# A change to a kernel

A Trainium2 kernel in Tile. Each change is traced through the code before it is run; then its result is given, and at the end why.

## The inputs

From the reference program:

~~~python
D_MODEL = 1024
BATCH = 1
SEQ = 512
DEPTH = 1
CONV_CH = 512
CONV_WIDTH = 31
N_HEADS = 8
N_KV_HEADS = 2
HEAD_DIM = 64
WINDOW = 128
ATTN_BLOCK = 128
N_GROUPS = 4
EXPERTS_PER_GROUP = 8
N_EXPERTS = N_GROUPS * EXPERTS_PER_GROUP
EXPERT_TOP_K = 2
D_FF_EXPERT = 512
MOE_BLOCK = 128
NORM_EPS = 1e-6
Q_DIM = N_HEADS * HEAD_DIM
KV_DIM = N_KV_HEADS * HEAD_DIM
IN_COLS = 2 * CONV_CH + Q_DIM + 2 * KV_DIM + 2 * D_MODEL
GDN_HEADS = 4
GDN_HEAD_DIM = 128
GDN_WIDTH = GDN_HEADS * GDN_HEAD_DIM
GDN_CONV = 4
GDN_CHUNK = 64
NSA_HEADS = 8
NSA_KV_GROUPS = 2
NSA_GROUP_HEADS = NSA_HEADS // NSA_KV_GROUPS
NSA_HEAD_DIM = 64
NSA_WIDTH = NSA_HEADS * NSA_HEAD_DIM
NSA_KV_WIDTH = NSA_KV_GROUPS * NSA_HEAD_DIM
CMP_BLOCK = 32
CMP_STRIDE = 16
CMP_HIDDEN = 128
SEL_BLOCK = 64
SEL_COUNT = 16
WINDOW_2 = 512
Q_BLOCK = 128
ROPE_THETA = 500000.0
ROPE_DIM = NSA_HEAD_DIM // 4
FORCED_SCORE = 1000.0
NEG_INF = -1e30
FFN_HIDDEN = -(-8 * D_MODEL // (3 * 256)) * 256
def setup_inputs(seed=0):
    out = dict(first_inputs(seed))
    for name, value in second_inputs(seed + 1).items():
        if name != "x":
            out[name + "_2"] = value
    return out
def setup_inputs(seed=0):
    import zlib
    import numpy as np
    out = dict(_drawn_inputs(seed))
    spreads = {}
    factors = {'g_mix': 3.058,
     'ln_conv_b': 3.007,
     'sinks': 4.038,
     'b_group': 8.911,
     'b_expert': 3.918,
     'mix_norm_gain_2': 4.753,
     'gdn_out_norm_gain_2': 7.884,
     'cmp_pos_k_2': 64.0,
     'cmp_pos_v_2': 64.0,
     'ffn_norm_gain_2': 13.988,
     'b_dw': 3.466}
    for name, (base, spread) in spreads.items():
        noise = np.random.default_rng([zlib.crc32(name.encode()), seed]).standard_normal(out[name].shape)
        drawn = base * np.exp(spread * noise) if base else spread * noise
        out[name] = jnp.asarray(drawn.astype(out[name].dtype))
    for name, factor in factors.items():
        out[name] = (out[name] * factor).astype(out[name].dtype)
    return out
~~~

## The kernel

This version passes the check below. Parts that the changes do not touch are left out, as marked.

~~~python
from collections import deque
import numpy as np
import concourse.bass as bass
import concourse.tile as tile
from concourse import mybir
F32 = mybir.dt.float32
F32R = mybir.dt.float32r
BF16 = mybir.dt.bfloat16
AF = mybir.ActivationFunctionType
ALU = mybir.AluOpType
AX = mybir.AxisListType
PSUM = bass.MemoryType.PSUM
P = 128
S = 512
D = 1024
NT = S // P
KD = D // P
EPS = 1e-6
NEG = -1e30
def _constants():
    c = {}
    k = np.arange(P)
# ... lines 23 to 40 left out
    same = (k[:, None] // 64) == (k[None, :] // 64)
# ... lines 42 to 70 left out
    for half in range(2):
# ... lines 72 to 76 left out
_CONST = _constants()
_CORDER = ["ident", "before", "slots", "desc", "swa_bias",
           "ones4", "sel4", "cum", "same", "lev", "dup", "rot", "gmask", "nmask", "cmask", "cvis", "cos", "sin"]
_COFF = {}
# ... lines 81 to 84 left out
_NC = _o
_PV = {}
# ... lines 87 to 91 left out
_RV = {}
# ... lines 93 to 101 left out
    def cols(a):
        return np.ascontiguousarray(a.reshape(-1, P).T)
# ... lines 104 to 131 left out
class Net:
    def __init__(self, tc, I, O, dbg=None):
        self.tc, self.nc, self.I, self.O = tc, tc.nc, I, O
        self.dbg = dbg or {}
        self.n = 0
        self.flip = 0
        self.in_b = False
        self.wflip = 0
        self.bg = deque()
        self.plan, self.ready, self.begun, self.timers, self.look = deque(), deque(), deque(), [], 2
    def nm(self, s):
        self.n += 1
        return f"{s}_{self.n}"
    def tap(self, name, ap):
        if name in self.dbg:
            self.nc.sync.dma_start(out=self.dbg[name], in_=ap)
    def ps(self):
        return self.psp.tile([P, 512], F32, tag="ps", name=self.nm("ps"))
    def ck(self, shape, dt=F32):
        return self.ckp.tile(shape, dt, tag="ck", name=self.nm("ck"))
    def small(self, shape, tag, dt=F32, bufs=None):
        return self.smp.tile(shape, dt, tag=tag, name=self.nm(tag), bufs=bufs)
    def split(self, src, K):
        nc = self.nc
        w = self.ck([P, 2, 8, P], F32R)
        wh, wl = w[:, 0], w[:, 1]
        h, l = wh[:, :K], wl[:, :K]
        if len(src.shape) == 4:
            h = h.rearrange("p k (g d) -> p k g d", g=src.shape[2])
            l = l.rearrange("p k (g d) -> p k g d", g=src.shape[2])
        nc.scalar.activation(out=h, in_=src, func=AF.Copy)
        self.wsub(l, src, h)
        return wh, wl
    def split_pair(self, srcs):
        nc = self.nc
        w = self.ck([P, 2, 8, P], F32R)
        wh, wl = w[:, 0], w[:, 1]
        for g, src in enumerate(srcs):
            d = slice(g * 64, (g + 1) * 64)
            nc.scalar.activation(out=wh[:, :, d], in_=src, func=AF.Copy)
            self.wsub(wl[:, :, d], src, wh[:, :, d])
        return wh, wl
    def wsub(self, out, src, h):
        self.wflip = (self.wflip + 1) % 3
        e = self.nc.gpsimd if self.wflip != 0 else self.nc.vector
        e.tensor_tensor(out=out, in0=src, in1=h.bitcast(F32), op=ALU.subtract)
    def cols(self, wv, c0, n, cw=256, load=None):
        box = {}
        load = load or self.chunk
        def tile_(i):
            per = cw // P
            if i % per == 0:
                box["w"] = load(wv, c0 + i * P, min(cw, (n - i) * P))
            j = i % per
            return self.split(box["w"][:, :, j * P:(j + 1) * P], wv.shape[1])
        return [lambda i=i: tile_(i) for i in range(n)]
    def qcols(self, wv, c0):
        box = {}
        def tile_(r):
            if r == 0:
                box["w"] = [self.chunk(wv, c0), self.chunk(wv, c0 + 256)]
            return self.split_pair([w[:, :, r * 64:(r + 1) * 64] for w in box["w"]])
        return [lambda r=r: tile_(r) for r in range(4)]
    def rows4(self, wv, c0, cw):
        t = self.ck([P, 4, cw])
        for g in range(2):
            self.nc.sync.dma_start(out=t[g * 64:(g + 1) * 64], in_=wv.v[g, :, :, c0:c0 + cw])
        return t
    def fill_w(self):
        while self.plan and len(self.ready) < 1 + self.look:
            self.ready.append(self.plan.popleft()())
    def next_w(self):
        self.fill_w()
        return self.ready.popleft()
    def after(self, n, fn):
        self.timers.append([n, fn])
    def tick(self):
        due = []
        for t in self.timers:
            t[0] -= 1
        while True:
            i = next((i for i, t in enumerate(self.timers) if t[0] <= 0), None)
            if i is None:
                return
            self.timers.pop(i)[1]()
    def settle(self):
        while self.timers:
            self.timers.pop(0)[1]()
    def proj(self):
        if self.begun:
            return self.begun.popleft()
        w = self.next_w()
        p = self.ps()
        self.mm3(p[:w[0].shape[-1]], *w, self.xh, self.xl, KD)
        return p
    def begin(self, n):
        ws = [self.next_w() for _ in range(n)]
        ps = [self.ps() for _ in range(n)]
        def half(i):
            c = slice(i * 256, i * 256 + 256)
            for w, p in zip(ws, ps):
                self.mm3(p[:w[0].shape[-1], c], *w, self.xh, self.xl, KD, cols=c)
        def finish():
            half(1)
            self.begun.extend(ps)
        half(0)
        return finish
    def branch(self, ah, al):
        w = self.next_w()
        p = self.ps()
        self.mm3(p, *w, ah, al, 4)
        return p
    def mm3(self, ps, wh, wl, xh, xl, K, cols=slice(None)):
        mm = self.nc.tensor.matmul
        part = cols != slice(None)
        for k in range(K):
            mm(ps, wh[:, k], xh[:, k, cols], start=k == 0, stop=False, skip_group_check=part)
            mm(ps, wh[:, k], xl[:, k, cols], start=False, stop=False, skip_group_check=part)
            mm(ps, wl[:, k], xh[:, k, cols], start=False, stop=k == K - 1, skip_group_check=part)
    def hilo(self, src, h, l, scale=None, bias_engine=None):
        nc = self.nc
        if scale is None:
            nc.scalar.activation(out=h, in_=src, func=AF.Copy)
            nc.vector.tensor_tensor(out=l, in0=src, in1=h.bitcast(F32), op=ALU.subtract)
        else:
            nc.scalar.activation(out=h, in_=src, func=AF.Copy, scale=scale)
            nc.vector.scalar_tensor_tensor(out=l, in0=src, scalar=scale, in1=h.bitcast(F32),
                                           op0=ALU.mult, op1=ALU.subtract)
    def evac(self, out, in_):
        self.flip ^= 1
        if self.flip:
            self.nc.scalar.activation(out=out, in_=in_, func=AF.Copy)
        else:
            self.nc.vector.tensor_copy(out=out, in_=in_)
    def sumsq(self, x, scratch):
        ss = self.small([P, 1], "ss", bufs=4)
        self.nc.scalar.activation(out=scratch, in_=x, func=AF.Square, accum_out=ss)
        return ss
    def inv_rms(self, ss, width=D, r=None):
        v = self.small(list(ss.shape), "v%d" % ss.shape[-1], bufs=4)
        self.nc.vector.tensor_scalar(out=v, in0=ss, scalar1=1.0 / width, scalar2=EPS, op0=ALU.mult, op1=ALU.add)
        if r is None:
            r = self.small(list(ss.shape), "r%d" % ss.shape[-1], bufs=4)
        return self.rsqrt(v, r)
    def new_x(self):
        h = [self.ck([P, 4, 512], F32R) for _ in range(2)]
        l = [self.ck([P, 4, 512], F32R) for _ in range(2)]
        self.xh, self.xl = Seg(h), Seg(l)
    def turn(self, xs, t):
        for c in range(2):
            pt = self.ps()
            for k in range(4):
                kk = c * 4 + k
                self.nc.tensor.transpose(pt[:, k * P:(k + 1) * P], xs[:, kk * P:(kk + 1) * P], self.ident)
            ts = slice(t * P, (t + 1) * P)
            self.hilo(pt.rearrange("p (k q) -> p k q", k=4), self.xh.t[c][:, :, ts], self.xl.t[c][:, :, ts])
    def rows_of(self, n):
        t = self.ck([P, 2, D])
        self.nc.sync.dma_start(out=t, in_=self.I[n].rearrange("o (a d) -> o a d", a=2).to_broadcast([P, 2, D]))
        return t
    def rsqrt(self, v, r):
        nc = self.nc
        t = self.small(list(v.shape), "nt%d" % v.shape[-1])
        nc.scalar.activation(out=r, in_=v, func=AF.Sqrt)
        nc.vector.reciprocal(out=r, in_=r)
        nc.vector.tensor_tensor(out=t, in0=r, in1=r, op=ALU.mult)
        nc.vector.tensor_tensor(out=t, in0=t, in1=v, op=ALU.mult)
        nc.vector.tensor_scalar(out=t, in0=t, scalar1=-0.5, scalar2=1.5, op0=ALU.mult, op1=ALU.add)
        nc.vector.tensor_tensor(out=r, in0=r, in1=t, op=ALU.mult)
        return r
    def masks(self):
# ... lines 303 to 307 left out
        for i, n in enumerate(("gmask", "nmask")):
            self.c[n] = self.cp.tile([P, P], BF16, name="c_" + n)
            nc.gpsimd.tensor_copy(out=self.c[n], in_=t[:, i * P:(i + 1) * P])
        self.c["ident"] = self.cp.tile([P, P], BF16, name="identb")
        nc.gpsimd.tensor_copy(out=self.c["ident"], in_=self.ident)
        cm = self.cp.tile([P, 160], F32, name="cmask")
        nc.gpsimd.tensor_copy(out=cm, in_=t[:, 2 * P:])
        self.c["cmask"], self.c["cvis"] = cm[:, :128], cm[:, 128:160]
    def pv(self, n):
        o, w = _PV[n]
        return self.pvt[:, o:o + w]
    def rv(self, n):
        o, w = _RV[n]
        return self.rvt[:, o:o + w]
    def cst(self, n):
        o, w = _COFF[n]
        return self.I["cst"][:, o:o + w]
    def run(self):
        tc, nc, I = self.tc, self.nc, self.I
        from contextlib import ExitStack
        with ExitStack() as es:
            self.es = es
            self.cp = es.enter_context(tc.tile_pool(name="const", bufs=1))
            self.ckp = es.enter_context(tc.tile_pool(name="ck", bufs=19))
            self.psp = es.enter_context(tc.tile_pool(name="psum", bufs=8, space=PSUM))
            self.h = self.cp.tile([P, NT, D], F32, name="h")
            self.ident = self.cp.tile([P, P], F32, name="ident")
# ... lines 335 to 340 left out
            self.ones = self.cp.tile([P, P], F32, name="ones")
            nc.gpsimd.memset(self.ones, 1.0)
            self.eps = self.cp.tile([P, 1], F32, name="eps")
            nc.gpsimd.memset(self.eps, EPS)
            with tc.tile_pool(name="small_a", bufs=3) as self.smp:
                self.phase_a()
            with tc.tile_pool(name="small_r", bufs=1) as self.smp:
                self.moe_route()
            with tc.tile_pool(name="small_m", bufs=2) as self.smp:
                self.moe()
            self.tap("h2", self.h)
            with tc.tile_pool(name="const_b", bufs=1) as self.cbp, tc.tile_pool(name="small_b", bufs=2) as self.smp:
                self.phase_b()
            with tc.tile_pool(name="small_f", bufs=3) as self.smp:
                self.ffn()
    def more_loads(self):
        tc, nc, I = self.tc, self.nc, self.I
        rows = I["rows_a"].rearrange("o (a d) -> o a d", a=2)
        for t in range(2, NT):
            nc.sync.dma_start(out=self.h[:, t], in_=I["x"][t * P:(t + 1) * P])
        self.pvt = self.cp.tile([P, _pv_n], F32, name="pvt")
        nc.sync.dma_start(out=self.pvt, in_=I["pv"])
        self.rvt = self.cp.tile([P, _rv_n], F32, name="rvt")
        nc.sync.dma_start(out=self.rvt, in_=I["rv"].to_broadcast([P, _rv_n]))
        self.route_c = self.cp.tile([P, 128 + 64 + 32], F32, name="route_c")
        nc.sync.dma_start(out=self.route_c, in_=I["cst"][:, _COFF["before"][0]:_COFF["before"][0] + 224])
        self.router = self.cp.tile([P, 8, 36], F32, name="router")
# ... lines 368 to 373 left out
    def later(self, fn):
        self.bg.append(fn)
    def pump(self, n=10 ** 9):
        while self.bg and n > 0:
            self.bg.popleft()()
            n -= 1
    def chunk(self, wv, c0, cw=256):
        t = self.ck([P, wv.shape[1], cw])
        self.nc.sync.dma_start(out=t, in_=wv[:, :, c0:c0 + cw])
        return t
    def phase_a(self):
        nc, I = self.nc, self.I
# ... lines 386 to 398 left out
        for t2 in range(2):
# ... lines 400 to 418 left out
        for r_ in range(4):
# ... lines 420 to 429 left out
        def conv_gate(c):
            sgs[c] = self.gate_tile()
        def tap(c, o):
            def go():
                if o == 0:
                    nc.vector.tensor_scalar(out=y[:, c], in0=v[:, c], scalar1=wdw[:, c, 30:31],
                                            scalar2=self.pv("b_dw")[:, c:c + 1], op0=ALU.mult, op1=ALU.add)
                else:
                    nc.vector.scalar_tensor_tensor(out=y[:, c, o:], in0=v[:, c, :512 - o], scalar=wdw[:, c, 30 - o:31 - o],
                                                   in1=y[:, c, o:], op0=ALU.mult, op1=ALU.add)
            return go
        def conv_a(c):
            pa = self.proj()
            nc.vector.tensor_tensor(out=v[:, c], in0=pa, in1=sgs.pop(c), op=ALU.mult)
            for o in range(31):
                self.later(tap(c, o))
# ... lines 446 to 483 left out
    def gate_tile(self):
        pg = self.proj()
        sg = self.small([P, 512], "sg", bufs=6)
        self.nc.scalar.activation(out=sg, in_=pg, func=AF.Sigmoid)
        return sg
    def swa(self, q, kv, fill):
        nc, I = self.nc, self.I
        mm = nc.tensor.matmul
        kT = kv[:, 0]
        V = kv[:, 2].rearrange("p (t c) -> p t c", t=NT)
# ... lines 494 to 497 left out
        po = {}
        def scores(qb, r2):
            nk = 128 if qb == 0 else 256
            k0 = max(qb - 1, 0) * P
# ... lines 502 to 525 left out
        def values(qb, r2, s):
# ... lines 527 to 530 left out
            for b in range(nb):
# ... lines 532 to 534 left out
                PT = self.small([P, 512], "PT", bufs=2)
# ... lines 536 to 558 left out
    def conv_norm(self, y):
# ... lines 560 to 575 left out
        nc.scalar.activation(out=rs, in_=pvv, func=AF.Sqrt, scale=1.0 / 512, bias=self.eps)
        nc.vector.reciprocal(out=rs, in_=rs)
        yh = self.ck([P, 4, 512], F32R)
        yl = self.ck([P, 4, 512], F32R)
        for c in range(4):
            nc.vector.tensor_tensor(out=y[:, c], in0=y[:, c], in1=rs, op=ALU.mult)
            nc.scalar.activation(out=y[:, c], in_=y[:, c], func=AF.Silu, scale=self.pv("ln_conv_g")[:, c:c + 1],
                                 bias=self.pv("ln_conv_b")[:, c:c + 1])
            self.hilo(y[:, c], yh[:, c], yl[:, c])
# ... lines 585 to 587 left out
        nc, I = self.nc, self.I
        def gu(i):
            for n in ("w_gate", "w_up"):
                for kk in range(2):
                    for e in (2 * i, 2 * i + 1):
                        yield (n, e, kk), I[n][e].rearrange("(p k) f -> p k f", p=P)[:, kk * 4:kk * 4 + 4]
        def dn(i):
            for jj in range(2):
                for e in (2 * i, 2 * i + 1):
                    yield ("w_down", e, jj), I["w_down"][e].rearrange("(p j) f -> p j f", p=P)[:, jj * 2:jj * 2 + 2]
# ... lines 598 to 604 left out
    def prefetch(self, upto):
        while self.loaded < upto:
            if next(self.loads, "end") == "end":
                break
    def start_moe(self):
        self.xnh = [self.ck([P, 2, 8, P], F32R) for _ in range(2)]
        self.xnl = [self.ck([P, 2, 8, P], F32R) for _ in range(2)]
        self.lg = self.cp.tile([P, NT, 36], F32, name="lg")
        self.tk = {}
    def tokens(self, t):
        nc = self.nc
        if t % 2 == 0:
            self.tk[t // 2] = {"x": self.ck([P, 2, 8, P]), "xT": self.ck([P, 2, 8, P]), "ss": self.small([P, 2], "ss2"),
                               "r": self.cp.tile([P, 2], F32, name=self.nm("rt"))}
        k = self.tk[t // 2]
        x = k["x"][:, t % 2]
        nc.scalar.activation(out=k["xT"][:, t % 2].rearrange("p k q -> p (k q)"), in_=self.h[:, t], func=AF.Square,
                             accum_out=k["ss"][:, t % 2:t % 2 + 1])
        nc.vector.tensor_tensor(out=x.rearrange("p k q -> p q k"), in0=self.h[:, t].rearrange("p (q k) -> p q k", k=8),
                                in1=self.rows[:, 1].rearrange("p (q k) -> p q k", k=8), op=ALU.mult)
    def logits(self, t):
        nc = self.nc
# ... lines 627 to 631 left out
        if t % 2 == 1:
            self.inv_rms(kk["ss"], r=kk["r"])
        for c in range(2):
            pt = self.ps()
# ... lines 636 to 638 left out
            if c:
                nc.scalar.activation(out=o, in_=i, func=AF.Copy)
            else:
                nc.vector.tensor_copy(out=o, in_=i)
        pl = self.ps()
        for k in range(KD):
            mm(pl[:36, :P], self.router[:, k], xT[:, k], start=k == 0, stop=k == KD - 1)
        lT = self.small([36, P], "lT", bufs=2)
        nc.vector.tensor_copy(out=lT, in_=pl[:36, :P])
# ... lines 648 to 654 left out
        for u in range(2):
            x, r, xh = kk["x"][:, u], kk["r"][:, u:u + 1], self.xnh[t // 2][:, u]
            nc.scalar.activation(out=x, in_=x, func=AF.Copy, scale=r)
            nc.scalar.activation(out=xh, in_=x, func=AF.Copy)
            nc.gpsimd.tensor_tensor(out=self.xnl[t // 2][:, u], in0=x, in1=xh.bitcast(F32), op=ALU.subtract)
    def moe_route(self):
        nc, I = self.nc, self.I
        mm = nc.tensor.matmul
        tt, ts_ = nc.vector.tensor_tensor, nc.vector.tensor_scalar
        U = self.route_c[:, 0:128]
        slots = self.route_c[:, 128:192]
        desc = self.route_c[:, 192:224]
        self.route(self.lg, U, slots, desc)
    def moe(self):
        D_prev = None
        quad = {}
        self.gather(0, quad)
        for i in range(16):
            self.prefetch(12 * i + 8 + 8)
            hm = self.gate_up(i, quad[i // 2])
            if i % 2 == 0:
                self.gather_back(i // 2, quad)
                if i < 14:
                    self.gather(i // 2 + 1, quad)
            if D_prev is not None:
                self.down(i - 1, D_prev, quad[(i - 1) // 2])
                if i % 2 == 0:
                    self.combine(quad.pop((i - 1) // 2), [0, 1])
            D_prev = hm
        self.combine(quad[7], [0])
        self.start_b()
        self.down(15, D_prev, quad[7])
        self.overflow()
        self.block2(quad.pop(7))
    def route(self, lg, U, slots, desc):
        nc = self.nc
        mm = nc.tensor.matmul
        tt, ts_ = nc.vector.tensor_tensor, nc.vector.tensor_scalar
        def bc(a, n):
            return a[:, :, None].to_broadcast([P, a.shape[1], n])
        def first_max(v, m, n):
            hot = self.small([P, NT, n], "hot%d" % n, bufs=4)
            tt(out=hot, in0=v, in1=bc(m, n), op=ALU.is_ge)
            tt(out=hot, in0=hot, in1=desc[:, None, :n].to_broadcast([P, NT, n]), op=ALU.mult)
            b = self.small([P, NT], "hm")
            nc.vector.tensor_reduce(out=b, in_=hot, axis=AX.X, op=ALU.max)
            tt(out=hot, in0=hot, in1=bc(b, n), op=ALU.is_equal)
            return hot
# ... lines 703 to 709 left out
        nc.vector.tensor_reduce(out=pg, in_=ge, axis=AX.X, op=ALU.add)
        nc.vector.reciprocal(out=pg, in_=pg)
        ghot = first_max(gl, gm, 4)
        pen = self.small([P, NT, 4], "pen")
        ts_(out=pen, in0=ghot, scalar1=-1.0, scalar2=-NEG, op0=ALU.add, op1=ALU.mult)
        el = self.small([P, NT, 32], "el")
        tt(out=el.rearrange("p t (g e) -> p t g e", g=4), in0=lg[:, :, 4:36].rearrange("p t (g e) -> p t g e", g=4),
# ... lines 717 to 727 left out
        w1 = self.small([P, NT], "w1")
        ts_(out=w1, in0=e2, scalar1=1.0, scalar2=None, op0=ALU.add)
        nc.vector.reciprocal(out=w1, in_=w1)
        tt(out=w1, in0=w1, in1=pg, op=ALU.mult)
        tt(out=e2, in0=e2, in1=w1, op=ALU.mult)
        M = self.small([P, NT, 32], "M")
        tt(out=M, in0=hot1, in1=hot2, op=ALU.add)
        C = self.small([P, NT, 32], "C")
# ... lines 736 to 741 left out
        self.wt = wt = self.cp.tile([P, NT, 32], F32, name="wt")
# ... lines 743 to 745 left out
        self.pos = pos = self.cp.tile([P, NT, 32], F32, name="pos")
        nc.vector.scalar_tensor_tensor(out=pos, in0=pr[:, :128].rearrange("p (t e) -> p t e", t=NT), scalar=1.0, in1=M,
                                       op0=ALU.add, op1=ALU.mult)
        ts_(out=pos, in0=pos, scalar1=-1.0, scalar2=None, op0=ALU.add)
        self.slots = slots
        pc = self.ps()
# ... lines 752 to 755 left out
        self.full = self.cp.tile([P, 1], mybir.dt.int32, name="full")
        nc.vector.tensor_copy(out=self.full, in_=full)
        self.tap("pos", pos)
        self.tap("wt", wt)
    def overflow(self):
        nc, tc, I = self.nc, self.tc, self.I
        mm, tt = nc.tensor.matmul, nc.vector.tensor_tensor
        full = nc.values_load(self.full[0:1, 0:1], min_val=0, max_val=S)
        with tc.If(full > 64):
            over = self.small([P, NT, 32], "over", bufs=1)
            nc.vector.tensor_scalar(out=over, in0=self.pos, scalar1=64.0, scalar2=None, op0=ALU.is_ge)
            tt(out=over, in0=over, in1=self.wt, op=ALU.mult)
            left = self.small([P, 1], "left", bufs=1)
            nc.vector.memset(left, 32.0)
            xT = [self.ck([P, 4, 512]) for _ in range(2)]
            for t2 in range(2):
                x = self.ck([P, 2, 8, P])
                tt(out=x, in0=self.xnh[t2].bitcast(F32), in1=self.xnl[t2].bitcast(F32), op=ALU.add)
                for k in range(KD):
                    pt = self.ps()
                    for t in range(2):
                        nc.tensor.transpose(pt[:, t * P:(t + 1) * P], x[:, t, k], self.ident)
                    self.evac(xT[k // 4][:, k % 4, t2 * 256:t2 * 256 + 256], pt[:, :256])
            with tc.For_i(0, 32, 1) as e:
                hot = self.small([P, 32], "hot", bufs=1)
                nc.vector.tensor_scalar(out=hot, in0=self.route_c[:, 192:224], scalar1=left, scalar2=None, op0=ALU.is_equal)
                sel = self.small([P, NT, 32], "sel", bufs=1)
                tt(out=sel, in0=over, in1=hot[:, None, :].to_broadcast([P, NT, 32]), op=ALU.mult)
                wc = self.small([P, NT], "wc", bufs=1)
                nc.vector.tensor_reduce(out=wc, in_=sel, axis=AX.X, op=ALU.add)
                nc.vector.tensor_scalar(out=left, in0=left, scalar1=-1.0, scalar2=None, op0=ALU.add)
                wv = {n: I[n][bass.ds(e, 1)].rearrange("o (p k) f -> p (o k) f", p=P) for n in ("w_gate", "w_up")}
                wd = I["w_down"][bass.ds(e, 1)].rearrange("o (j p) f -> p (o j) f", p=P)
                hT = self.ck([P, 4, 512])
                for j in range(4):
                    w = self.ck([P, 2, KD, P])
                    pp = [self.ps() for _ in range(2)]
                    for i, n in enumerate(("w_gate", "w_up")):
                        nc.sync.dma_start(out=w[:, i], in_=wv[n][:, :, j * P:(j + 1) * P])
                        for k in range(KD):
                            mm(pp[i], w[:, i, k], xT[k // 4][:, k % 4], start=k == 0, stop=k == KD - 1)
                    nc.scalar.activation(out=hT[:, j], in_=pp[0], func=AF.Silu)
                    tt(out=hT[:, j], in0=hT[:, j], in1=pp[1], op=ALU.mult)
                for half in range(2):
                    fs = slice(half * 512, half * 512 + 512)
                    w = self.ck([P, 4, 512])
                    nc.sync.dma_start(out=w, in_=wd[:, :, fs])
                    for t in range(NT):
                        p = self.ps()
                        for j in range(4):
                            mm(p, hT[:, j, t * P:(t + 1) * P], w[:, j], start=j == 0, stop=j == 3)
                        nc.vector.scalar_tensor_tensor(out=self.h[:, t, fs], in0=p, scalar=wc[:, t:t + 1], in1=self.h[:, t, fs],
                                                       op0=ALU.mult, op1=ALU.add)
    def gather(self, qd, quad):
        nc = self.nc
        mm = nc.tensor.matmul
        es = slice(4 * qd, 4 * qd + 4)
        oh = self.small([P, NT, 4, 64], "oh", F32R)
        for t in range(NT):
            nc.vector.tensor_tensor(out=oh[:, t], in0=self.pos[:, t, es, None].to_broadcast([P, 4, 64]),
                                    in1=self.slots[:, None, :].to_broadcast([P, 4, 64]), op=ALU.is_equal)
        xg = self.ck([P, 8, 256])
        for k2 in range(4):
# ... lines 819 to 825 left out
            self.evac(xg[:, 2 * k2:2 * k2 + 2], pg.rearrange("p (k s) -> p k s", k=2))
        quad[qd] = {"xg": xg, "oh": oh}
    def gather_back(self, qd, quad):
        nc = self.nc
        oh = quad[qd]["oh"]
        ohT = self.small([P, 2, 512], "ohT", F32R)
        ws = self.small([P, 2], "ws")
        for j in range(2):
            ohw = self.small([P, NT, 2, 64], "ohw", bufs=1)
            e0 = 4 * qd + 2 * j
            nc.gpsimd.tensor_tensor(out=ohw, in0=oh[:, :, 2 * j:2 * j + 2].bitcast(F32),
                                    in1=self.wt[:, :, e0:e0 + 2, None].to_broadcast([P, NT, 2, 64]), op=ALU.mult)
            pt = self.ps()
            for t in range(NT):
                nc.tensor.transpose(pt[:, t * P:(t + 1) * P], ohw[:, t].rearrange("p e s -> p (e s)"), self.ident)
            nc.vector.tensor_reduce(out=ws[:, j:j + 1], in_=pt, axis=AX.X, op=ALU.add)
            nc.vector.tensor_scalar(out=ohT[:, j], in0=pt, scalar1=0.0, scalar2=None, op0=ALU.is_gt)
        quad[qd].update(ohT=ohT, ws=ws)
    def gate_up(self, i, q):
        nc = self.nc
# ... lines 846 to 861 left out
        return hm
    def down(self, i, hm, q):
        nc = self.nc
        mm = nc.tensor.matmul
        pt = self.ps()
        for j in range(4):
            nc.tensor.transpose(pt[:, j * P:(j + 1) * P], hm[:, j], self.ident)
        hT = self.small([P, 4, P], "hT")
        self.evac(hT, pt.rearrange("p (j s) -> p j s", j=4))
        py = [self.ps() for _ in range(2)]
        for jj in range(2):
            w = [self.chunks.pop(("w_down", 2 * i + a, jj)) for a in range(2)]
            for j in range(2):
                for half in range(2):
                    for a in range(2):
                        ss = slice(a * 64, a * 64 + 64)
                        mm(py[half][ss], hT[:, jj * 2 + j, ss], w[a][:, j, half * 512:half * 512 + 512],
                           start=jj == 0 and j == 0, stop=jj == 1 and j == 1, skip_group_check=True)
        if i % 2 == 0:
            q["yh"] = self.ck([P, 2, D], F32R)
            q["yl"] = self.ck([P, 2, D], F32R)
        for half in range(2):
            fs = slice(half * 512, half * 512 + 512)
            self.hilo(py[half], q["yh"][:, i % 2, fs], q["yl"][:, i % 2, fs], scale=q["ws"][:, i % 2:i % 2 + 1])
    def combine(self, q, pairs, done=None):
        nc = self.nc
        mm = nc.tensor.matmul
        for t in range(NT):
            for half in range(2):
                fs = slice(half * 512, half * 512 + 512)
                pc = self.ps()
                for j in pairs:
                    l = q["ohT"][:, j, t * P:(t + 1) * P]
                    mm(pc, l, q["yh"][:, j, fs], start=j == pairs[0], stop=False)
                    mm(pc, l, q["yl"][:, j, fs], start=False, stop=j == pairs[-1])
                nc.vector.tensor_tensor(out=self.h[:, t, fs], in0=self.h[:, t, fs], in1=pc, op=ALU.add)
            if done:
                done(t)
    def s2(self, shape=(P, 512), dt=F32):
        return self.small(list(shape), "s2", dt, bufs=9)
    def start_b(self):
        nc, I = self.nc, self.I
        self.c = c = dict(self.c)
        n0, n1 = _COFF["ones4"][0], _COFF["rot"][0] + P
        cb = self.ck([P, n1 - n0])
        nc.sync.dma_start(out=cb, in_=I["cst"][:, n0:n1])
        for n in ("ones4", "sel4", "cum", "same", "lev", "dup", "rot"):
            o, w = _COFF[n]
            c[n] = cb[:, o - n0:o - n0 + w]
        self.rows = self.rows_of("rows_b")
        self.wi2 = I["w_in_2"].rearrange("(k p) f -> p k f", p=P)
        wi = self.wi2
        self.plan.append(self.misc_w)
        self.plan.extend(self.cols(wi, 0, 12))
        for i in range(3):
            self.plan.extend(self.cols(wi, 2568 + i * 256, 2))
        self.plan.extend(self.qcols(wi, 2056) + self.cols(wi, 1536, 4))
        ga, wa = self.cols(wi, 3360, KD), self.cols(I["w_branch_gdn_2"].rearrange("(k p) f -> p k f", p=P), 0, KD, 512)
        for f in range(KD):
            self.plan.extend([ga[f], wa[f]])
        gb, wb = self.cols(wi, 4384, KD), self.cols(Rows4(I["w_branch_nsa_2"]), 0, KD, 512, self.rows4)
        self.plan.extend(gb[:2])
        for f in range(KD):
            self.plan.extend(gb[f + 2:f + 3] + [wb[f]])
    def misc_w(self):
        nc = self.nc
        raw = self.ck([P, 8, 32])
        nc.sync.dma_start(out=raw, in_=self.I["w_misc"])
        w = self.ck([P, 2, 8, 32], F32R)
        nc.scalar.activation(out=w[:, 0], in_=raw, func=AF.Copy)
        nc.vector.tensor_tensor(out=w[:, 1], in0=raw, in1=w[:, 0].bitcast(F32), op=ALU.subtract)
        return w[:, 0], w[:, 1]
    def block2(self, q):
        nc = self.nc
        ts_ = nc.vector.tensor_scalar
        xs = [self.ck([P, 2, D]) for _ in range(2)]
        ss = self.small([P, 2, NT], "ss2", bufs=1)
        def stats(t):
            h, x = self.h[:, t], xs[t // 2][:, t % 2]
            nc.scalar.activation(out=x, in_=h, func=AF.Square, accum_out=ss[:, 0, t:t + 1])
            nc.vector.tensor_tensor(out=h, in0=h, in1=self.rows[:, 0], op=ALU.mult)
            nc.scalar.activation(out=x, in_=h, func=AF.Square, accum_out=ss[:, 1, t:t + 1])
            nc.gpsimd.tensor_tensor(out=x, in0=h, in1=self.rows[:, 1], op=ALU.mult)
        self.combine(q, [1], done=stats)
        v = self.small([P, 2, NT], "v2", bufs=1)
        iv = self.small([P, NT], "iv", bufs=1)
        ts_(out=v[:, 0], in0=ss[:, 0], scalar1=1.0 / D, scalar2=EPS, op0=ALU.mult, op1=ALU.add)
        nc.vector.reciprocal(out=iv, in_=v[:, 0])
        ts_(out=v[:, 1], in0=ss[:, 1], scalar1=1.0 / D, scalar2=None, op0=ALU.mult)
        nc.vector.tensor_tensor(out=v[:, 1], in0=v[:, 1], in1=iv, op=ALU.mult)
        ts_(out=v[:, 1], in0=v[:, 1], scalar1=EPS, scalar2=None, op0=ALU.add)
        r = self.small([P, 2, NT], "r2", bufs=1)
        self.rsqrt(v, r)
        r12 = self.small([P, NT], "r12", bufs=1)
        nc.vector.tensor_tensor(out=r12, in0=r[:, 0], in1=r[:, 1], op=ALU.mult)
        self.new_x()
        for t in range(NT):
            x = xs[t // 2][:, t % 2]
            nc.scalar.activation(out=x, in_=x, func=AF.Copy, scale=r12[:, t:t + 1])
            self.turn(x, t)
        for t in range(NT):
            nc.gpsimd.tensor_scalar(out=self.h[:, t], in0=self.h[:, t], scalar1=r[:, 0, t:t + 1], scalar2=None, op0=ALU.mult)
    def phase_b(self):
        nc, I = self.nc, self.I
        self.in_b = True
        tt = nc.vector.tensor_tensor
        self.misc()
        self.gdn_qkv()
        self.weave([self.gdn_prep(h) for h in range(4)])
        self.weave([self.gdn_scan()], self.nsa_proj(), every=2)
        self.compress()
        self.weave([self.nsa()], self.gdn_out() + self.merge_a(), every=3)
        mh, ml = [], []
        self.merge_b(mh, ml)
        self.out_proj(Seg(mh), Seg(ml), done=self.ffn_x, then=self.ffn_t)
    def weave(self, threads, fill=(), every=1):
        fill, n = deque(fill), 0
# ... lines 979 to 991 left out
    def misc(self):
        nc, I, c = self.nc, self.I, self.c
        mm, tt = nc.tensor.matmul, nc.vector.tensor_tensor
        ts_ = nc.vector.tensor_scalar
        keep = lambda n, w: self.cbp.tile([P, NT, w], F32, name=n)
        s = lambda n: self.small([P, NT, 4], n, bufs=1)
# ... lines 998 to 1001 left out
        self.brow = self.cbp.tile([4, 512], F32, name="brow")
        self.grow = self.cbp.tile([4, 512], F32, name="grow")
        self.beta, self.gates = keep("beta", 4), keep("gates", 24)
        self.ngc, self.be, self.ekd = keep("ngc", 4), keep("be", 4), keep("ekd", 4)
        mt = self.small([P, NT, 32], "mt", bufs=1)
        z, az, e, u, g, gc, gl = (s(n) for n in ("z", "az", "e", "u", "g", "gc", "gl"))
        def one():
# ... lines 1009 to 1012 left out
            tt(out=z, in0=mt[:, :, 4:8], in1=row("dt_bias"), op=ALU.add)
            ts_(out=az, in0=z, scalar1=-1.0, scalar2=None, op0=ALU.mult)
            tt(out=az, in0=az, in1=z, op=ALU.min)
            nc.scalar.activation(out=self.brow, in_=mT[:4], func=AF.Sigmoid)
            nc.scalar.activation(out=self.beta, in_=mt[:, :, 0:4], func=AF.Sigmoid)
            nc.scalar.activation(out=self.gates, in_=mt[:, :, 8:32], func=AF.Sigmoid)
            nc.scalar.activation(out=e, in_=az, func=AF.Exp)
            ts_(out=u, in0=e, scalar1=1.0, scalar2=None, op0=ALU.add)
        def two():
            ea = self.small([P, 4], "ea", bufs=1)
            nc.scalar.activation(out=ea, in_=self.rv("a_log"), func=AF.Exp)
            nc.scalar.activation(out=g, in_=u, func=AF.Ln)
            ts_(out=az, in0=u, scalar1=-1.0, scalar2=None, op0=ALU.add)
            tt(out=e, in0=e, in1=az, op=ALU.subtract)
            nc.vector.reciprocal(out=u, in_=u)
            tt(out=e, in0=e, in1=u, op=ALU.mult)
            tt(out=g, in0=g, in1=e, op=ALU.add)
            ts_(out=z, in0=z, scalar1=0.0, scalar2=None, op0=ALU.max)
            tt(out=g, in0=g, in1=z, op=ALU.add)
            ts_(out=ea, in0=ea, scalar1=-1.0, scalar2=None, op0=ALU.mult)
            tt(out=g, in0=g, in1=ea[:, None, :].to_broadcast([P, NT, 4]), op=ALU.mult)
            self.tap("ld", g)
        def three():
# ... lines 1036 to 1044 left out
            tt(out=gl, in0=v(16), in1=gc, op=ALU.subtract)
            ts_(out=self.ngc, in0=gc, scalar1=-1.0, scalar2=None, op0=ALU.mult)
            nc.vector.tensor_copy(out=self.grow, in_=pr[:4])
            nc.scalar.activation(out=self.ekd, in_=gl, func=AF.Exp)
            nc.scalar.activation(out=self.be, in_=gc, func=AF.Exp)
            tt(out=self.be, in0=self.be, in1=self.beta, op=ALU.mult)
        self.after(2, one)
        self.after(4, two)
        self.after(6, three)
    def gdn_qkv(self):
        nc, c = self.nc, self.c
# ... lines 1056 to 1059 left out
        for part in (0, 1, 2):
            dst = self.qkv[part] = self.ck([P, 4, 512])
            ns = self.ps() if part != 2 else None
            for h in range(4):
# ... lines 1064 to 1066 left out
                y = dst[:, h]
                nc.scalar.activation(out=y, in_=p, func=AF.Copy, scale=cw[:, ch, 3:4])
                for o in range(1, 4):
                    nc.vector.scalar_tensor_tensor(out=y[:, o:], in0=p[:, :512 - o], scalar=cw[:, ch, 3 - o:4 - o],
# ... lines 1071 to 1076 left out
            if ns is not None:
                rs = self.s2((4, 512))
                def root(rs=rs, ns=ns, part=part):
                    nc.scalar.activation(out=rs, in_=ns[:4], func=AF.Sqrt, bias=self.eps[:4])
                    nc.vector.reciprocal(out=rs, in_=rs)
                    if part == 0:
                        nc.vector.tensor_scalar(out=rs, in0=rs, scalar1=128 ** -0.5, scalar2=None, op0=ALU.mult)
                def scale(h, rs=rs, dst=dst):
                    pb = self.ps()
                    mm(pb, sel[:4, h], rs, start=True, stop=True)
                    nc.vector.tensor_tensor(out=dst[:, h], in0=dst[:, h], in1=pb, op=ALU.mult)
# ... lines 1088 to 1095 left out
        self.glc = self.cbp.tile([P, 4, 8], F32, name="glc")
    def gdn_prep(self, h):
# ... lines 1098 to 1123 left out
        AT = self.AT[:, h].rearrange("p t m -> p (t m)")
# ... lines 1125 to 1138 left out
        XT = self.TT[:, h]
# ... lines 1140 to 1147 left out
        X = self.X[:, h].rearrange("p t m -> p (t m)")
        nc.scalar.activation(out=X, in_=px, func=AF.Copy)
        yield
        for i in range(1, 6):
# ... lines 1152 to 1157 left out
            Y = self.s2()
# ... lines 1159 to 1178 left out
    def gdn_out(self):
        nc = self.nc
        def tile_z(h):
            if h == 0:
                self.oah, self.oal = self.ck([P, 4, 512], F32R), self.ck([P, 4, 512], F32R)
            p = self.proj()
            z = self.s2()
            nc.scalar.activation(out=z, in_=p, func=AF.Silu)
            nc.vector.tensor_tensor(out=z, in0=z, in1=self.oT[:, h], op=ALU.mult)
            self.hilo(z, self.oah[:, h], self.oal[:, h])
        return [lambda h=h: tile_z(h) for h in range(4)]
# ... lines 1190 to 1244 left out
    def rope(self, p, out):
        nc, c = self.nc, self.c
        raw = self.s2()
        nc.scalar.activation(out=raw, in_=p, func=AF.Copy)
        def turn():
            pr = self.ps()
            nc.tensor.matmul(pr, c["rot"], raw, start=True, stop=True)
            nc.vector.tensor_tensor(out=out, in0=pr, in1=self.cs[:, 1], op=ALU.mult)
            nc.gpsimd.tensor_tensor(out=raw, in0=raw, in1=self.cs[:, 0], op=ALU.mult)
            nc.vector.tensor_tensor(out=out, in0=out, in1=raw, op=ALU.add)
        self.after(1, turn)
    def nsa_proj(self):
        nc, I = self.nc, self.I
        def start():
            self.cs = self.ck([P, 2, 512])
            nc.sync.dma_start(out=self.cs, in_=I["cst"][:, _COFF["cos"][0]:_COFF["cos"][0] + 1024].rearrange("p (a t) -> p a t", a=2))
            self.nc_ = self.ck([P, 2, 512])
            self.nk = self.ck([P, 4, 512])
            self.nv = self.nk[:, 2:4].rearrange("p a (t c) -> p a t c", t=NT)
            self.nq = self.ck([P, 4, 512])
        def query(r):
            self.rope(self.proj(), self.nq[:, r])
        def key(i):
            self.rope(self.proj(), self.nc_[:, 0] if i == 0 else self.nk[:, i - 1])
        def value(i):
# ... lines 1270 to 1274 left out
            self.evac(vT, p)
            def turn():
                pt = self.ps()
                for t in range(NT):
                    nc.tensor.transpose(pt[:, t * P:(t + 1) * P], vT[:, t * P:(t + 1) * P], self.ident)
                self.evac(self.nv[:, i - 1], pt.rearrange("p (t c) -> p t c", t=NT))
            self.after(1, turn)
        def both(f, g):
            def go():
                f()
                g()
            return go
# ... lines 1287 to 1290 left out
    def compress(self):
        nc, I, c = self.nc, self.I, self.c
        mm = nc.tensor.matmul
        dup = c["dup"].rearrange("p (g m) -> p g m", g=2)
        self.KC = self.cbp.tile([P, 2, 32], F32, name="KC")
        self.VC = self.cbp.tile([32, 2, 64], F32, name="VC")
        nc.gpsimd.memset(self.KC, 0.0)
        nc.gpsimd.memset(self.VC, 0.0)
        for n, src in (("k", self.nc_[:, 0]), ("v", self.nc_[:, 1])):
# ... lines 1300 to 1303 left out
            E = self.ck([P, 3, 256])
# ... lines 1305 to 1330 left out
    def nsa(self):
# ... lines 1332 to 1361 left out
        def cmp_values(qb, sc):
            po[qb] = self.ps()
            for g in range(2):
                pt = self.ps()
                for r in range(4):
                    nc.tensor.transpose(pt[:32, r * P:(r + 1) * P], sc[:, g, r], self.ident)
                PT = self.s2()
                nc.scalar.activation(out=PT[:32], in_=pt[:32], func=AF.Copy)
                mm(po[qb][g * 64:g * 64 + 64], self.VC[:, g], PT[:32], start=True, stop=False, skip_group_check=True)
        def scores(qb, ty, r2):
            nk = (qb + 1) * P
            qs = slice(qb * P, (qb + 1) * P)
# ... lines 1374 to 1391 left out
        def values(qb, ty, r2, Pt):
            for b in range(qb + 1):
# ... lines 1394 to 1396 left out
                PT = self.s2()
# ... lines 1398 to 1418 left out
    def merge_a(self):
        nc, I = self.nc, self.I
        def tile_a(f):
            if f == 0:
                self.part = [self.ck([P, 4, 512]) for _ in range(2)]
            pg = self.proj()
            sg = self.s2()
            nc.scalar.activation(out=sg, in_=pg, func=AF.Sigmoid)
            pb = self.branch(self.oah, self.oal)
            nc.vector.tensor_tensor(out=self.part[f // 4][:, f % 4], in0=pb, in1=sg, op=ALU.mult)
        return [lambda f=f: tile_a(f) for f in range(KD)]
    def merge_b(self, mh, ml):
        nc, I = self.nc, self.I
        gates = {}
        def gate(f):
            pg = self.proj()
            gates[f] = self.s2()
            nc.scalar.activation(out=gates[f], in_=pg, func=AF.Sigmoid)
# ... lines 1437 to 1461 left out
        xs = self.xs[:, t % 2]
# ... lines 1463 to 1465 left out
    def ffn_t(self, t):
        self.turn(self.xs_of[t], t)
    def ffn(self):
        nc, I = self.nc, self.I
# ... lines 1470 to 1472 left out
        def wtile(f, a, box={}):
            if a == 0:
                box["w"] = w = self.small([P, 2, KD, P], "wf")
                for b in range(2):
                    nc.sync.dma_start(out=w[:, b], in_=wg[:, b, :, f * P:(f + 1) * P])
            return self.split(box["w"][:, a], KD)
# ... lines 1479 to 1496 left out
        self.rows = self.ck([P, D])
        nc.sync.dma_start(out=self.rows, in_=I["rows_c"][:, D:].to_broadcast([P, D]))
        self.out_proj(Seg(hh), Seg(hl), done=self.final)
    def final(self, t):
        nc = self.nc
        r = self.inv_rms(self.sumsq(self.h[:, t], self.ck([P, D])))
        nc.vector.scalar_tensor_tensor(out=self.h[:, t], in0=self.h[:, t], scalar=r, in1=self.rows, op0=ALU.mult, op1=ALU.mult)
        nc.sync.dma_start(out=self.O["out"][t * P:(t + 1) * P], in_=self.h[:, t])
    def out_plan(self, w):
        nc = self.nc
        wv = w.rearrange("(k p) f -> p k f", p=P)
        K = wv.shape[1]
        def chunk(half, kc):
            n = min(4, K - kc)
            raw = self.ck([P, n, 512])
            nc.sync.dma_start(out=raw, in_=wv[:, kc:kc + n, half * 512:half * 512 + 512])
            wh, wl = self.ck([P, n, 512], F32R), self.ck([P, n, 512], F32R)
            for k in range(n):
                nc.scalar.activation(out=wh[:, k], in_=raw[:, k], func=AF.Copy)
                self.wsub(wl[:, k], raw[:, k], wh[:, k])
            return half, kc, n, wh, wl
# ... lines 1518 to 1520 left out
    def out_ahead(self, n):
        while self.oplan and len(self.oready) < n:
            self.oready.append(self.oplan.popleft()())
    def out_proj(self, ah, al, done=None, then=None):
        nc = self.nc
        mm = nc.tensor.matmul
        K = self.oK
# ... lines 1528 to 1534 left out
            def step(kc, k, wh, wl, t):
                kk = kc + k
                ts = slice(t * P, (t + 1) * P)
                mm(acc[t], ah[:, kk, ts], wh[:, k], start=kk == 0, stop=False)
                mm(acc[t], ah[:, kk, ts], wl[:, k], start=False, stop=False)
                mm(acc[t], al[:, kk, ts], wh[:, k], start=False, stop=kk == K - 1)
# ... lines 1541 to 1560 left out
    def __init__(self, w):
        self.v = w.rearrange("(g r d) f -> g d r f", g=2, d=64)
        self.shape = (P, 4)
class Seg:
    def __init__(self, tiles):
        self.t = tiles
    def __getitem__(self, i):
        p, k = i[0], i[1]
        return self.t[k // 4][(p, k % 4) + tuple(i[2:])]
def program(tc, I, O, dbg=None):
    Net(tc, I, O, dbg).run()
def kernel(**inputs):
    import concourse.bacc as bacc
    from concourse.bass_utils import run_bass_kernel_spmd
    arrays = _layout(inputs)
    nc = bacc.Bacc("TRN2", target_bir_lowering=False, num_devices=1)
    ins = {n: nc.dram_tensor("in_" + n, a.shape, mybir.dt.from_np(a.dtype), kind="ExternalInput").ap() for n, a in arrays.items()}
    out = nc.dram_tensor("out", (S, D), F32, kind="ExternalOutput").ap()
    with tile.TileContext(nc) as tc:
        program(tc, ins, {"out": out})
    r = run_bass_kernel_spmd(nc, [{"in_" + n: a for n, a in arrays.items()}], core_ids=[0])
    return r.results[0]["out"].reshape(1, S, D)
~~~

## The check

Each version is built for the chip and then run in the instruction-level simulator with its race detector on. The run must end, and the outputs must be finite and agree with the reference within bounds. A version can fail by a data race, a semaphore race, a deadlock, NaN or inf, wrong values, a read of memory that it has not written, or a refusal by the build. The simulator fills memory that was never written with NaN and refuses most reads of bytes that still belong to an earlier tile. Tile gives a tile its slot at its first write; tiles of one tag take their slots in the order in which the code first writes them, while other ready work may be reordered; a deadlock over slots is found when the kernel is built.

## Change 1, to the kernel above

~~~diff
--- before.py
+++ after.py
@@ -923,6 +923,7 @@
         self.plan.extend(gb[:2])
         for f in range(KD):
             self.plan.extend(gb[f + 2:f + 3] + [wb[f]])
+        self.fill_w()
     def misc_w(self):
         nc = self.nc
         raw = self.ck([P, 8, 32])
@@ -935,32 +936,42 @@
         nc = self.nc
         ts_ = nc.vector.tensor_scalar
         xs = [self.ck([P, 2, D]) for _ in range(2)]
-        ss = self.small([P, 2, NT], "ss2", bufs=1)
+        ss, v, r = ([self.cp.tile([P, 2, 2], F32, name=self.nm(n)) for _ in range(2)] for n in ("b_ss", "b_v", "b_r"))
+        self.new_x()
         def stats(t):
-            h, x = self.h[:, t], xs[t // 2][:, t % 2]
-            nc.scalar.activation(out=x, in_=h, func=AF.Square, accum_out=ss[:, 0, t:t + 1])
+            h, x, s = self.h[:, t], xs[t // 2][:, t % 2], ss[t // 2]
+            nc.scalar.activation(out=x, in_=h, func=AF.Square, accum_out=s[:, 0, t % 2:t % 2 + 1])
             nc.vector.tensor_tensor(out=h, in0=h, in1=self.rows[:, 0], op=ALU.mult)
-            nc.scalar.activation(out=x, in_=h, func=AF.Square, accum_out=ss[:, 1, t:t + 1])
-            nc.gpsimd.tensor_tensor(out=x, in0=h, in1=self.rows[:, 1], op=ALU.mult)
+            nc.scalar.activation(out=x, in_=h, func=AF.Square, accum_out=s[:, 1, t % 2:t % 2 + 1])
+        def pair(t2):
+            s, v_, r_ = ss[t2], v[t2], r[t2]
+            iv = self.small([P, 2], "iv")
+            ts_(out=v_[:, 0], in0=s[:, 0], scalar1=1.0 / D, scalar2=EPS, op0=ALU.mult, op1=ALU.add)
+            nc.vector.reciprocal(out=iv, in_=v_[:, 0])
+            ts_(out=v_[:, 1], in0=s[:, 1], scalar1=1.0 / D, scalar2=None, op0=ALU.mult)
+            nc.vector.tensor_tensor(out=v_[:, 1], in0=v_[:, 1], in1=iv, op=ALU.mult)
+            ts_(out=v_[:, 1], in0=v_[:, 1], scalar1=EPS, scalar2=None, op0=ALU.add)
+            self.rsqrt(v_, r_)
+            r12 = self.small([P, 2], "r12")
+            nc.vector.tensor_tensor(out=r12, in0=r_[:, 0], in1=r_[:, 1], op=ALU.mult)
+            for u in range(2):
+                x, t = xs[t2][:, u], 2 * t2 + u
+                nc.vector.scalar_tensor_tensor(out=x, in0=self.h[:, t], scalar=r12[:, u:u + 1], in1=self.rows[:, 1],
+                                               op0=ALU.mult, op1=ALU.mult)
         self.combine(q, [1], done=stats)
-        v = self.small([P, 2, NT], "v2", bufs=1)
-        iv = self.small([P, NT], "iv", bufs=1)
-        ts_(out=v[:, 0], in0=ss[:, 0], scalar1=1.0 / D, scalar2=EPS, op0=ALU.mult, op1=ALU.add)
-        nc.vector.reciprocal(out=iv, in_=v[:, 0])
-        ts_(out=v[:, 1], in0=ss[:, 1], scalar1=1.0 / D, scalar2=None, op0=ALU.mult)
-        nc.vector.tensor_tensor(out=v[:, 1], in0=v[:, 1], in1=iv, op=ALU.mult)
-        ts_(out=v[:, 1], in0=v[:, 1], scalar1=EPS, scalar2=None, op0=ALU.add)
-        r = self.small([P, 2, NT], "r2", bufs=1)
-        self.rsqrt(v, r)
-        r12 = self.small([P, NT], "r12", bufs=1)
-        nc.vector.tensor_tensor(out=r12, in0=r[:, 0], in1=r[:, 1], op=ALU.mult)
-        self.new_x()
-        for t in range(NT):
-            x = xs[t // 2][:, t % 2]
-            nc.scalar.activation(out=x, in_=x, func=AF.Copy, scale=r12[:, t:t + 1])
-            self.turn(x, t)
-        for t in range(NT):
-            nc.gpsimd.tensor_scalar(out=self.h[:, t], in0=self.h[:, t], scalar1=r[:, 0, t:t + 1], scalar2=None, op0=ALU.mult)
+        pair(0)
+        for t in (0, 1):
+            self.turn(xs[0][:, t], t)
+        finish = self.begin(2)
+        pair(1)
+        for t in (2, 3):
+            self.turn(xs[1][:, t - 2], t)
+        finish()
+        def residual():
+            for t in range(NT):
+                nc.gpsimd.tensor_scalar(out=self.h[:, t], in0=self.h[:, t], scalar1=r[t // 2][:, 0, t % 2:t % 2 + 1], scalar2=None,
+                                        op0=ALU.mult)
+        self.after(8, residual)
     def phase_b(self):
         nc, I = self.nc, self.I
         self.in_b = True
~~~

### Trace

1. Hunks in order.
 - `start_b`: adds `self.fill_w()`, drawing up to `1 + look` weight tiles from tag "ck".
 - `block2` top: `ss`, `v`, `r` become two `[P, 2, 2]` tiles each in `cp`; `new_x()` moves up.
 - `stats`: accumulates into `s[:, 0|1, t % 2]`; the GpSimd multiply into `x` goes.
 - `pair(t2)`: new statistics per token pair, tags "iv", "r12", "nt2", and a VectorE write of `x`.
 - Tail: `pair(0)`, turns 0 and 1, `begin(2)`, `pair(1)`, turns 2 and 3, `finish()`; the scaling of `h` becomes a timer, `after(8, residual)`.

2. Early `fill_w`: what does it fetch? `plan` receives `misc_w` first, then `cols(wi, 0, 12)`. With the printed `look` of 2 it runs three closures: `misc_w` (raw, w), column tile 0 (`chunk` of 256 columns, then `split`), and column tile 1 (`split` of the same chunk). That is six first writes in "ck". Any reassignment of `look` in `phase_a` is left out.
 `I["w_misc"]` and `self.wi2` are DRAM inputs. `split` reads the chunk after its DMA and writes both halves of `w`. `wsub` puts SBUF operands on GpSimd or VectorE, which is legal. No `smp` tile is involved, so the later closing of `small_m` does not touch these.

3. Do 19 "ck" slots suffice at that point? Held across it on printed lines: `xnh` 2, `xnl` 2, `yh` and `yl` of quad 7, `cb`, `rows`, and four `w_down` chunks that `down(15)` still reads: 12. Adding misc raw, misc w, chunk, w0 and w1 gives 17. The misc raw and chunk finish with instructions already written before `down(15)`. `gate_up` is left out, but `xg` and its weights have no later printed reader. The count stays under 19.

4. Overflow block: held on entry are `xnh`/`xnl` 4, `yh`/`yl` 2, `cb`, `rows`, three ready weights: 11. `xT` adds 2, giving 13; the two `x` tiles make 15. In the loop come `hT` and then the `w` tiles, each of whose readers follows it directly in the body. Even with both `x` held, `hT` makes 16 and three slots rotate for `w`. No `w` has to outlive the next one, so no cycle over slots arises.

5. `block2` slots: held are `yh`, `yl`, `cb`, `rows`, three weights, `xs` 2, then `xh`/`xl` 4: 13. `new_x()` moved before `stats`, but a slot is taken at the first write: `xs[0]`, `xs[1]` in `stats`, then `xh.t[0]`, `xl.t[0]`, `xh.t[1]`, `xl.t[1]` in turn 0.
 In `begin(2)`, the first `next_w` finds 3 ready and pops misc; the second tops up from column tile 2 (new chunk, new w) and pops tile 0. That reaches 15 held, still below 19.

6. `ss`: are both columns written before `pair` reads? `combine(q, [1], done=stats)` runs `stats` for t = 0, 1, 2, 3 before `pair(0)`. t=0 writes `ss[0][:, 0, 0:1]` and `[:, 1, 0:1]`; t=1 the second columns; t=2 and 3 fill `ss[1]`. So `s[:, 0]` and `s[:, 1]` are whole `[P, 2]` reads.
 The names come from `self.nm`, hence are distinct in the bufs=1 pool, like the passing `name=self.nm("rt")` tiles. Growth is six 16-byte tiles before padding; the pool total cannot be formed.

7. Arithmetic of `pair`. `v_[:, 0] = s0/D + EPS`; `iv` is its reciprocal; `v_[:, 1] = s1/D * iv + EPS`. `rsqrt(v_, r_)` uses tag "nt2" with shape `[P, 2, 2]`, matching. `r12 = r0*r1`. `x = (h * r12) * rows[:, 1]`, with `h` already multiplied by `rows[:, 0]` in `stats`. The old value was `(h * rows1) * r12`: same product, different rounding order. Has `h` already been scaled by `r[:, 0]`? No: `residual` is only registered after both pairs. The scratch squares in `x` are overwritten on VectorE after ScalarE wrote them, a dependency that Tile orders. All operands start at partition 0, so the quadrant hazard does not arise.

8. `begin(2)` reads `xh` before turns 2 and 3. `half(0)` has `c = slice(0, 256)`; `turn` wrote `ts` 0:128 and 128:256 for all eight k through `xh.t[0]` and `xh.t[1]`. `finish` reads 256:512 after turns 2 and 3 in code. No unwritten column is read.

9. Does the second `start` damage the first half? `half(1)` issues `start=k == 0` on `p[..., 256:512]` of the same bank. The Trainium skill, PSUM page, says that the clear takes the bits of the whole bank in those quadrants but leaves the data. Columns 0:256 have received k = 7 with `stop` and get no later matmul, so they keep their sums. Columns 256:512 overwrite on the first matmul and add afterwards. The two products are in separate tiles, hence separate banks; the misc one writes `p[:32, c]`.

10. PSUM slots: four `pt` tiles, two `begin` tiles, four more `pt`. The two begun tiles stay held while six of eight banks rotate; each `pt` is read by `hilo` in the same turn. No block there.

11. Who consumes `begun`? `phase_b` calls `misc()` first, then `gdn_qkv`; `proj` pops `begun` before asking `next_w`. The order misc, tile 0 matches the plan order. `misc`'s fetching line is left out, yet `proj` carries `p[:w[0].shape[-1]]`, a width only the 32-column misc weight needs. Ready then holds tiles 1 and 2, so later consumption stays in order.

12. Late `residual`: its operands are `self.h` and `r`, both in `cp`, alive after `small_m` closes. GpSimd sees SBUF only. When must it have run? The next printed consumers of the residual are `out_proj(..., done=self.ffn_x, ...)` at the end of `phase_b`, after many projections. The `tick` and `settle` calls lie in lines left out; `misc` registers timers of 2, 4 and 6 on the same mechanism, and `rope` relies on it with 1 for values needed in `nsa`. Nothing printed in `misc` or `gdn_qkv` reads `h`, so a count of 8 falls well before its use.

13. Weighing: no printed line gives a certain fault. The riskiest access is the half-width accumulation into a shared bank, closed by `half(0)` finishing its groups before `finish` starts the second half. The remaining uncertainty is the unprinted ticking, the unseen slot holders in `gate_up`, and the space total. The forecast is that the version passes.

Verdict before the run: it passes the check (chance of passing: 86 in 100).

### Result

The version deadlocked.

~~~text
DeadlockException: Deadlock detected!
Tile ck_848_5170 (needed by I-5162, BassTileConditionalBlock from kernel.py::764) is waiting for a slot of tag 'ck' of pool 'ck' (bufs=19); only 11 of that tag's slots are held (by ck_271_2036, ck_272_2037, ck_273_2038, ck_274_2039, ck_823_5064, ck_824_5065, ck_833_5102, ck_834_5104, ck_836_5108, ck_838_5113, ck_839_5116), but this control-flow block can't start until as many are free as its body uses.
If the tiles on a line above must be live at the same time, raise bufs= for their tag or give some of them another tag.
  line 1590, in kernel: with tile.TileContext(nc) as tc:
~~~

## Trying a fix

The message says that the block opened by `with tc.If(full > 64):` cannot start: 11 of 19 "ck" slots are held, which leaves 8, fewer than its body uses. The names recount as `xnh`/`xnl` 271 to 274, `yh`/`yl` 823 and 824, `cb` 833, `rows` 834, and ready weights 836, 838 and 839; 848 is the body's first `x`. The body writes two `xT`, two `x`, one `hT` and six `w` tiles, 11 in all. Step 4 let slots rotate, but the block claims them before it starts. The three weights come from the added `self.fill_w()` in `start_b`, and their readers follow `overflow()`, so they cannot be freed. Without them 8 are held and 11 free. This repair keeps weights out of `ready` across the block; filling right after `overflow()` still readies them before `block2`.

~~~diff
--- before.py
+++ after.py
@@ -686,4 +686,5 @@
         self.down(15, D_prev, quad[7])
         self.overflow()
+        self.fill_w()
         self.block2(quad.pop(7))
     def route(self, lg, U, slots, desc):
@@ -924,5 +925,4 @@
         for f in range(KD):
             self.plan.extend(gb[f + 2:f + 3] + [wb[f]])
-        self.fill_w()
     def misc_w(self):
         nc = self.nc
~~~

At the block 8 slots are again held and 11 are free, as in the passing kernel. After it `xnh`/`xnl` have no printed reader, so `yh`, `yl`, `cb`, `rows`, three weights, `xs` and the four activation tiles make 13, and `begin` adds few. The risks left are faults the deadlock hid: the unprinted ticking of `residual`, and slots or banks in `phase_b`. None is visible in the printed lines, so a pass is likely. Chance of passing: 85 in 100.

The patched version passed the check.

The run confirms that filling `ready` after `self.overflow()` removes the slot shortage, and that the `block2` rewrite passes with it; the patched version was not run on a chip. The patch cures the fault for the check. It gives up drawing the three weights before `down(15)` and across the block. The run shows that 11 free slots suffice; the body's claim of all 11 is inferred, since no message prints it.

## Why change 1 failed

Tile schedules a `tc.If` block as one unit: where its body, as here, uses fewer tiles of the tag than its `bufs`, it waits until as many slots of the tag are free as tiles of that tag are first written in its body. Tiles whose readers come after the block and depend on it, as the weights' readers do here through `self.h`, keep their slots until it has run, so they and the block wait for each other. Before the change no weight was drawn ahead across the block (only `cb` and `rows` were loaded before it for later use), and 11 free slots were enough.

On a chip. The build stops while the instructions are being ordered, so no program exists and nothing reaches a chip.

The trace in hindsight. Step 4 went wrong. It reached the right 11 held tiles, then concluded "`hT` makes 16 and three slots rotate for `w`". It counted the tiles live at once, as in straight-line code, and never tested whether `with tc.If(full > 64):` finds as many slots free as tiles are first written in its body. Setting the body's `self.ck` tiles against the 8 free slots would have shown the shortage.

Step 2 also miscounts: "six first writes" should be five (misc raw, misc w, one chunk, two splits), as step 3 then adds. Step 3's 17 is a count for the moment before `down(15)` and is not at fault. Step 13 wrongly forecast a pass: it named the half-width accumulation as the riskiest access and passed over the block; the patched version passes with that accumulation unchanged.

To carry over. When a change makes tiles live across a Tile `If` block whose body, as here, uses fewer tiles of that tag than its `bufs`, count every tile of that tag first written in the body, with Python loops unrolled and a `tc.For_i` body taken once, against the slots left free at entry; a peak of live tiles with rotation inside the block is too low a count.
